# A change to a kernel

A Trainium2 kernel in Tile. Each change is traced through the code before it is run; then its result is given, and at the end why.

## The inputs

From the reference program:

~~~python
D_MODEL = 1024
BATCH = 1
SEQ = 128
DEPTH = 1
DEC_BATCH = 1
DEC_SEQ = 2048
PAST_LEN = 128
GRID_W = 64
W_BR = 512
N_BRANCH = 3
H_A = 4
DK = 128
DV = 128
CONV_K = 3
DELTA_CHUNK = 64
G_B = 4
CH_B = W_BR // G_B
CHUNK_B = 128
G_C = 4
CH_C = W_BR // G_C
N_IN = 3 * W_BR + 4 * H_A + 6 * W_BR + N_BRANCH * D_MODEL
EPS = 1e-6
kernel_name = 'hybrid_delta_sgu_fourier_flow_step'
_drawn_inputs = setup_inputs
def setup_inputs(seed: int = 0) -> dict:
    key = jax.random.key(seed)
    ks = jax.random.split(key, 24)
    nrm = lambda k, s: jax.random.normal(k, s, jnp.float32)
    dt = jnp.exp(jax.random.uniform(ks[8], (DEPTH, 2, H_A), jnp.float32) * (np.log(0.1) - np.log(0.001)) + np.log(0.001))
    return {
        'x_prompt': nrm(ks[0], (BATCH, SEQ, D_MODEL)),
        'x_sample': nrm(ks[1], (DEC_BATCH, DEC_SEQ, D_MODEL)),
        'state_delta': 0.5 * nrm(ks[2], (DEC_BATCH, DEPTH, 2, H_A, DK, DV)),
        'c': nrm(ks[3], (DEC_BATCH, D_MODEL)),
        'c_ctx': nrm(ks[4], (D_MODEL,)),
        'ln_g': 1.0 + 0.05 * nrm(ks[5], (DEPTH, D_MODEL)),
        'w_ada': 0.5 * D_MODEL ** -0.5 * nrm(ks[6], (DEPTH, D_MODEL, 3 * D_MODEL)),
        'b_ada': 0.02 * nrm(ks[7], (DEPTH, 3 * D_MODEL)),
        'w_in': D_MODEL ** -0.5 * nrm(ks[9], (DEPTH, D_MODEL, N_IN)),
        'conv_w': CONV_K ** -0.5 * nrm(ks[10], (DEPTH, CONV_K, 3 * W_BR)),
        'a_log': jnp.log(jax.random.uniform(ks[11], (DEPTH, 2, H_A), jnp.float32, 1.0, 16.0)),
        'dt_bias': dt + jnp.log(-jnp.expm1(-dt)),
        'o_norm_g': 1.0 + 0.05 * nrm(ks[12], (DEPTH, DV)),
        'sgu_norm_g': 1.0 + 0.05 * nrm(ks[13], (DEPTH, W_BR)),
        'w_spatial': CHUNK_B ** -0.5 * nrm(ks[14], (DEPTH, G_B, CHUNK_B, CHUNK_B)),
        'b_spatial': 1.0 + 0.02 * nrm(ks[15], (DEPTH, G_B, CHUNK_B)),
        'w_branch': W_BR ** -0.5 * nrm(ks[16], (DEPTH, N_BRANCH, W_BR, D_MODEL)),
        'w_out': D_MODEL ** -0.5 * nrm(ks[17], (DEPTH, D_MODEL, D_MODEL)),
        'final_g': 1.0 + 0.05 * nrm(ks[18], (D_MODEL,)),
    }
def setup_inputs(seed=0):
    import zlib
    import numpy as np
    out = dict(_drawn_inputs(seed))
    spreads = {}
    factors = {'state_delta': 4.312, 'o_norm_g': 8.0, 'sgu_norm_g': 8.0, 'b_spatial': 8.0}
    for name, (base, spread) in spreads.items():
        noise = np.random.default_rng([zlib.crc32(name.encode()), seed]).standard_normal(out[name].shape)
        drawn = base * np.exp(spread * noise) if base else spread * noise
        out[name] = __import__('jax').numpy.asarray(drawn.astype(out[name].dtype))
    for name, factor in factors.items():
        out[name] = (out[name] * factor).astype(out[name].dtype)
    return out
~~~

## The kernel

This version passes the check below. Parts that the changes do not touch are left out, as marked.

~~~python
import math
from contextlib import ExitStack
import numpy as np
import concourse.bass as bass
import concourse.tile as tile
from concourse import mybir
from concourse._compat import with_exitstack
F32 = mybir.dt.float32
F16 = mybir.dt.float16
I32 = mybir.dt.int32
BF16 = mybir.dt.bfloat16
AF = mybir.ActivationFunctionType
ALU = mybir.AluOpType
PSUM = bass.MemoryType.PSUM
DRAM = bass.MemoryType.DRAM
AX = mybir.AxisListType
P = 128
D = 1024
KT = 8
NS = 2048
NP = 128
NTOK = NS + NP
NCH = NTOK // P
H = 4
WB = 512
EPS = 1e-6
C_QKV, C_BD, C_ZA, C_U, C_V, C_ZB, C_XC, C_ZC, C_G = 0, 1536, 1552, 2064, 2576, 3088, 3600, 4112, 4624
QUOTA = 2.0
FS = 4096.0
TBS = [(0, 512), (512, 512), (1024, 512), (1536, 512), (2048, 128)]
_CONSTS = [
    ("ident", P), ("ones", P), ("tri_f", P), ("tri_b", P), ("neg_f", P), ("neg_b", P),
    ("m1f", 2), ("m1b", 2), ("m2f", 1), ("m2b", 1), ("bm", 4),
    ("dft2", P), ("dftcs", 2 * P), ("dftms", P),
    ("rc", P), ("rms", P), ("rmc", P), ("rxa", P), ("rxb", P),
]
_COFF = {}
_n = 0
for _name, _w in _CONSTS:
    _COFF[_name] = (_n, _n + _w)
    _n += _w
_CW = _n
_CF = _COFF["dft2"][0]
def _const_array():
# ... lines 45 to 63 left out
    f = np.zeros((64, 64))
    for n_, (kind, k) in enumerate(planes):
        ang = 2 * np.pi * (c * k % 64) / 64
        f[:, n_] = (np.cos(ang) if kind == "c" else np.sin(ang)) / 8.0
    d2 = np.zeros((P, 64, 2))
    for r in range(2):
# ... lines 70 to 78 left out
    def bd(ms):
        m = np.zeros((P, P))
        for n_, x in enumerate(ms):
            m[n_ * 32:(n_ + 1) * 32, n_ * 32:(n_ + 1) * 32] = x
        return m
    out["rc"] = bd([C32] * 4)
    out["rms"] = bd([-S32] * 4)
    out["rmc"] = bd([-C32] * 4)
    out["rxa"] = bd([C32, -S32, -S32, -S32])
    out["rxb"] = bd([-S32, -C32, -C32, -C32])
    return np.ascontiguousarray(np.concatenate([out[n_] for n_, _ in _CONSTS], 1).astype(np.float32))
class _W:
    pass
@with_exitstack
def hybrid_flow_kernel(ctx: ExitStack, tc: tile.TileContext, x_prompt, x_sample, state_delta, c, c_ctx, ln_g, w_ada,
# ... lines 94 to 96 left out
    V, A, G, PE, SY = nc.vector, nc.scalar, nc.gpsimd, nc.tensor, nc.sync
    uid = [0]
    def nm(s):
        uid[0] += 1
        return f"{s}_{uid[0]}"
    def pool(stack, name, bufs, **kw):
        return stack.enter_context(tc.tile_pool(name=name, bufs=bufs, **kw))
    def sb(pl, shape, tag, dt=F32, bufs=None):
        kw = {} if bufs is None else {"bufs": bufs}
        return pl.tile(list(shape), dt, tag=tag, name=nm(tag), **kw)
    cp = pool(ctx, "cp", 1)
    xnp = pool(ctx, "xnp", 1)
    wp = pool(ctx, "wp", 2)
    drp = pool(ctx, "drp", 1, space=DRAM)
    ps_mm = pool(ctx, "ps_mm", 3, space=PSUM)
    ps_d = pool(ctx, "ps_d", 3, space=PSUM)
    ps_x = pool(ctx, "ps_x", 2, space=PSUM)
    ep = pool(ctx, "ep", 2)
    def bank(pl, shape, tag="b"):
        return pl.tile(list(shape), F32, tag=tag, name=nm(tag))
    def dram(name, shape, dt=F32):
        return drp.tile(list(shape), dt, tag=name, name=name)
    cst = sb(cp, [P, _CF], "cst")
    SY.dma_start(cst, consts[:, 0:_CF])
    K = {n_: cst[:, a:b] for n_, (a, b) in _COFF.items() if b <= _CF}
# ... lines 122 to 126 left out
    def mm(out, l, r, start=True, stop=True):
        PE.matmul(out, l, r, start=start, stop=stop)
    def rsqrt(out, ss, mul, w):
        G.tensor_scalar(out, ss, mul, EPS, ALU.mult, ALU.add)
        G.tensor_tensor(out, out, mhalf.to_broadcast([P, w]), ALU.pow)
    def scales(ss, pl, tag):
        ps = bank(ps_x, [P, 1])
        sb16 = sb(pl, [P, 1], tag + "b", BF16)
        V.tensor_copy(sb16, ss)
        mm(ps, ones16, sb16)
        t = sb(pl, [P, 4], tag)
        V.tensor_copy(t[:, 0:1], ps)
        h = t[:, 3:4].bitcast(I32)
        V.tensor_scalar(h, t[:, 0:1].bitcast(I32), 24, None, ALU.logical_shift_right)
        V.tensor_scalar(t[:, 1:2].bitcast(I32), h, -8388608.0, 204.0 * 8388608, ALU.mult, ALU.add)
        V.tensor_scalar(t[:, 2:3].bitcast(I32), h, 8388608.0, 50.0 * 8388608, ALU.mult, ALU.add)
        return t[:, 1:2], t[:, 2:3]
    def load_w(src, nkt, cols=P, hi=None, lo=None, tag="w", bufs=5):
        w = _W()
        st = sb(wp, [P, nkt, cols], "wst", bufs=2)
        SY.dma_start(st, src.rearrange("(k p) c -> p k c", p=P))
        w.hi = sb(wp, [P, nkt, cols], tag + "hi", F16, bufs=bufs) if hi is None else hi
        w.lo = sb(wp, [P, nkt, cols], tag + "lo", F16, bufs=bufs) if lo is None else lo
        ss = sb(wp, [P, 1], "wss", bufs=4)
        A.activation(w.lo, st, AF.Square, accum_out=ss)
        s, inv = scales(ss, wp, "wsc")
        A.activation(w.hi, st, AF.Copy, scale=s)
        V.scalar_tensor_tensor(w.lo, st, s, w.hi, ALU.mult, ALU.subtract)
        w.inv = sb(wp, [P, 1], "winv", bufs=10)
        V.tensor_mul(w.inv, inv, isx)
        return w
    xh = sb(xnp, [P, KT, NTOK], "xh", F16)
    xl = sb(xnp, [P, KT, NTOK], "xl", F16)
    def gemm_T(ps, w, c0, rh, rl, nkt=KT, start=True, stop=True):
        for k in range(nkt):
            mm(ps, w.hi[:, k, c0:c0 + P], rh[:, k, :], start and k == 0, False)
            mm(ps, w.hi[:, k, c0:c0 + P], rl[:, k, :], False, False)
            mm(ps, w.lo[:, k, c0:c0 + P], rh[:, k, :], False, stop and k == nkt - 1)
    def gemm_N(ps, lh, ll, w, c0, n, nkt=KT):
        for k in range(nkt):
            mm(ps, lh[:, k, :], w.hi[:, k, c0:c0 + n], k == 0, False)
            mm(ps, lh[:, k, :], w.lo[:, k, c0:c0 + n], False, False)
            mm(ps, ll[:, k, :], w.hi[:, k, c0:c0 + n], False, k == nkt - 1)
    w_in_, w_ada_, b_ada_ = w_in[0], w_ada[0], b_ada[0]
    xs_, xp_ = x_sample[0], x_prompt[0]
    def xrows(t0, n):
        return xs_[t0:t0 + n, :] if t0 < NS else xp_[t0 - NS:t0 - NS + n, :]
    wlist = []
# ... lines 175 to 178 left out
        for db in range(KT):
# ... lines 180 to 182 left out
    def fetch(upto):
        while len(wdone) < min(upto, len(wlist)):
            src, nkt, tag, bufs = wlist[len(wdone)]
            wdone.append(load_w(src, nkt, tag=tag, bufs=bufs))
    def getw(n=1, ahead=0):
        i = wnext[0]
        wnext[0] += n
        fetch(i + n + ahead)
        r = wdone[i:i + n]
        return r[0] if n == 1 else r
    def ahead(n):
        fetch(wnext[0] + n)
    class Pace:
        def __init__(self):
            self.gen, self.acc, self.quota = None, 0.0, 1.0
        def start(self, gen, quota):
            self.gen, self.acc, self.quota = gen, 0.0, quota
        def tick(self, us):
            self.acc += us
            while self.gen is not None and self.acc >= self.quota:
                self.acc -= self.quota
                if next(self.gen, 0) == 0:
                    self.gen = None
        def drain(self):
            while self.gen is not None:
                if next(self.gen, 0) == 0:
                    self.gen = None
    pace = Pace()
    NPRM = 65
# ... lines 212 to 235 left out
        st = sb(p0p, [P, KT, 256], "ast", bufs=3)
        SY.dma_start(st, w_ada_[:, blk * 256:(blk + 1) * 256].rearrange("(k p) c -> p k c", p=P))
        ps = bank(ps_d, [2, 256])
# ... lines 239 to 252 left out
    V.tensor_add(bss[:, 2:3], bss[:, 0:1], bss[:, 1:2])
    sx, isx = scales(bss[:, 2:3], cp, "xsc")
    V.tensor_scalar(ms, ms, sx, None, ALU.mult)
    V.tensor_scalar(sh, sh, sx, None, ALU.mult)
    szD = dram("sz", [H, P, NTOK])
    zaw = getw(4)
    for t0, tn in TBS:
        g = 0 if t0 < NS else 1
        nt = tn // P
        xt = sb(p0p, [P, nt, D], "xt")
        SY.dma_start(xt, xrows(t0, tn).rearrange("(j p) d -> p j d", p=P))
        jk = sb(p0p, [P, D], "jk", F16, bufs=1)
        xss = sb(p0p, [P, nt], "xss")
        for j in range(nt):
            A.activation(jk, xt[:, j, :], AF.Square, accum_out=xss[:, j:j + 1])
        rs = sb(p0p, [P, nt], "rs")
        rsqrt(rs, xss, 1.0 / D, nt)
        for j in range(nt):
            V.tensor_scalar(xt[:, j, :], xt[:, j, :], rs[:, j:j + 1], None, ALU.mult)
        for k in range(KT):
# ... lines 273 to 276 left out
            V.tensor_scalar(t, ps, ms[:, k, g:g + 1], sh[:, k, g:g + 1], ALU.mult, ALU.add)
            A.copy(xh[:, k, t0:t0 + tn], t)
            G.tensor_tensor(xl[:, k, t0:t0 + tn], t, xh[:, k, t0:t0 + tn], ALU.subtract)
        for g in range(4):
            ps = bank(ps_mm, [P, tn])
            gemm_T(ps, zaw[g], 0, xh[:, :, t0:t0 + tn], xl[:, :, t0:t0 + tn])
            sg = sb(ep, [P, tn], "sg", bufs=4)
            A.activation(sg, ps, AF.Sigmoid, scale=zaw[g].inv)
            V.scalar_tensor_tensor(sg, ps, zaw[g].inv, sg, ALU.mult, ALU.mult)
            SY.dma_start(szD[g, :, t0:t0 + tn], sg)
    p0.close()
    ahead(2)
    LP = NTOK + 4
    dps = ExitStack()
    dp = pool(dps, "dp", 1, side="right")
    dsh = [P, 2, NCH, H]
    beta, eg, egl, ed, neg = [sb(dp, dsh, n_) for n_ in ("beta", "eg", "egl", "ed", "neg")]
    decD = [dram(f"dec{t}", [P, 2, WB]) for t in range(NCH)]
    qkvD = dram("qkv", [12, P, LP - 2])
    dl = ExitStack()
    dq = pool(dl, "dqa", 1, side="right")
    a1 = ExitStack()
    a1p = pool(a1, "a1p", 2)
    def decays():
        bdw = load_w(w_in_[:, C_BD:C_BD + 16], KT, 16)
# ... lines 302 to 305 left out
        for d in range(2):
            A.activation(beta[:, d], pbv[:, 0, d], AF.Sigmoid, scale=bdw.inv)
        yield 1
        NH = 2 * NCH * H
        dec = sb(a1p, [P, 2, NCH, H], "dec", bufs=1)
        for d in range(2):
            V.tensor_scalar(dec[:, d], pbv[:, 1, d], bdw.inv, None, ALU.mult)
        dtb = sb(a1p, [P, 2, H], "dtb", bufs=1)
        al = sb(a1p, [P, 2, H], "al", bufs=1)
        SY.dma_start(dtb, dt_bias.rearrange("o d h -> o (d h)").to_broadcast([P, 8]).rearrange("p (d h) -> p d h", d=2))
        SY.dma_start(al, a_log.rearrange("o d h -> o (d h)").to_broadcast([P, 8]).rearrange("p (d h) -> p d h", d=2))
        A.activation(al, al, AF.Exp)
        for d in range(2):
            V.tensor_tensor(dec[:, d], dec[:, d], dtb[:, d, :].rearrange("p (o h) -> p o h", o=1).to_broadcast([P, NCH, H]), ALU.add)
        flat = lambda t: t.rearrange("p d c h -> p (d c h)")
        e0 = sb(a1p, [P, NH], "e0", bufs=1)
        V.scalar_tensor_tensor(e0, flat(dec), -1.0, flat(dec), ALU.mult, ALU.max)
        A.activation(e0, e0, AF.Exp, scale=-1.0)
        e1 = sb(a1p, [P, NH], "e1", bufs=1)
        V.tensor_scalar(e1, e0, 1.0, None, ALU.add)
# ... lines 326 to 336 left out
        for d in range(2):
            V.scalar_tensor_tensor(gg[:, d], e2.rearrange("p (d c h) -> p d c h", d=2, h=H)[:, d], -1.0,
                                   al[:, d, :].rearrange("p (o h) -> p o h", o=1).to_broadcast([P, NCH, H]), ALU.mult, ALU.mult)
        pg = bank(ps_d, [P, 2, NH])
        HN = NH // 2
# ... lines 342 to 347 left out
        A.activation(flat(egl), pg[:, 1, :], AF.Exp)
        V.tensor_tensor(flat(ed), pg[:, 1, :], flat(gam), ALU.subtract)
        A.activation(flat(ed), flat(ed), AF.Exp)
        V.tensor_scalar(flat(neg), flat(eg), -1.0, None, ALU.mult)
# ... lines 352 to 355 left out
            PE.transpose(pt, flat(gam)[:, d * HN:(d + 1) * HN], ident)
            gr = sb(a1p, [HN, P], "gr", bufs=1)
            V.tensor_copy(gr, pt)
            SY.dma_start(gamR[d], gr)
        for t in range(NCH):
            row = sb(dq, [P, 2, H, P], "dc")
            for d in range(2):
                SY.dma_start(row[:, d], gamR[d, t * H:(t + 1) * H, :].rearrange("h (o i) -> o h i", o=1).to_broadcast([P, H, P]))
            for d in range(2):
                for h in range(H):
                    V.scalar_tensor_tensor(row[:, d, h, :], row[:, d, h, :], gam[:, d, t, h:h + 1], K["neg_f" if d == 0 else "neg_b"], ALU.subtract, ALU.min)
            yield 1
            A.activation(row, row, AF.Exp)
            SY.dma_start(decD[t], row.rearrange("p d h i -> p d (h i)"))
            yield 1
    pace.start(decays(), 5.0)
    for ct in range(12):
        w = getw(1, 2)
        for half in range(1):
            raw = sb(a1p, [P, LP], "raw")
            G.memset(raw[:, 0:1], 0.0)
            G.memset(raw[:, NS + 1:NS + 3], 0.0)
            G.memset(raw[:, LP - 1:LP], 0.0)
            for t0, tn in TBS:
                ps = bank(ps_mm, [P, tn])
                gemm_T(ps, w, 0, xh[:, :, t0:t0 + tn], xl[:, :, t0:t0 + tn])
                o = t0 + 1 if t0 < NS else t0 + 3
                A.activation(raw[:, o:o + tn], ps, AF.Copy, scale=w.inv)
                pace.tick(tn / 100)
            y = sb(a1p, [P, LP - 2], "cy")
            V.tensor_scalar(y, raw[:, 0:LP - 2], convw(0, ct), None, ALU.mult)
            V.scalar_tensor_tensor(y, raw[:, 1:LP - 1], convw(1, ct), y, ALU.mult, ALU.add)
            V.scalar_tensor_tensor(y, raw[:, 2:LP], convw(2, ct), y, ALU.mult, ALU.add)
            A.activation(raw[:, 1:LP - 1], y, AF.Sigmoid)
            G.tensor_tensor(y, y, raw[:, 1:LP - 1], ALU.mult)
            SY.dma_start(qkvD[ct], y)
    pace.drain()
    a1.close()
    qkT = [dram(f"qkT{t}", [P, 2, WB]) for t in range(NCH)]
    kvD = [dram(f"kv{t}", [P, 2, WB]) for t in range(NCH)]
    nD = [[dram(f"n{d}_{t}", [P, 2, WB], F16) for t in range(NCH)] for d in range(2)]
    qkD = [[dram(f"qk{d}_{t}", [P, WB]) for t in range(NCH)] for d in range(2)]
    ofD = [dram(f"of{t}", [P, WB]) for t in range(NCH)]
    obD = [dram(f"br{n}", [4, P, NTOK]) for n in range(3)]
    oss = [sb(cp, [P, 20], f"oss{n}") for n in range(3)]
    GROUPS = [list(range(0, 4)), list(range(4, 8)), list(range(8, 12)), list(range(12, 16)), [16]]
    ndD = [dram(f"nd{g}", [2, P, len(ts), H, 32]) for g, ts in enumerate(GROUPS)]
    eD = [dram(f"ei{g}", [2, P, len(ts), H, P], F16) for g, ts in enumerate(GROUPS)]
    e32D = [dram(f"es{g}", [2, P, len(ts), H, 32]) for g, ts in enumerate(GROUPS)]
    hs = lambda h: slice(h * P, (h + 1) * P)
    def chunk_off(t):
        return t * P if t < 16 else NS + 2
    def bc(col, n):
        return col.rearrange("p (h o) -> p h o", o=1).to_broadcast([P, H, n])
    def h3(ap):
        return ap.rearrange("p (h x) -> p h x", h=H)
    def prep(g, ci, t):
        tok = sb(dq, [P, 2, WB], "tok")
        qn = sb(dq, [P, WB], "qn")
        ss = sb(dq, [P, 2, H], "ss2", bufs=2)
        for part in range(3):
            ps = bank(ps_d, [P, WB])
# ... lines 418 to 424 left out
            sq = sb(dq, [P, WB], "sq")
            A.activation(sq, ps, AF.Square)
            V.tensor_reduce(ss[:, part, :], h3(sq), AX.X, ALU.add)
            G.tensor_scalar(ss[:, part, :], ss[:, part, :], EPS, None, ALU.add)
            G.tensor_tensor(ss[:, part, :], ss[:, part, :], mhalf.to_broadcast([P, H]), ALU.pow)
            if part == 0:
                G.tensor_scalar(ss[:, 0, :], ss[:, 0, :], P ** -0.5, None, ALU.mult)
            V.tensor_tensor(h3(qn if part == 0 else tok[:, 0, :]), h3(ps), bc(ss[:, part, :], P), ALU.mult)
            yield 1
        SY.dma_start(kvD[t], tok)
        T = sb(dq, [P, 2, WB], "T")
        for part in range(2):
            ps = bank(ps_d, [P, WB])
            for h in range(H):
                PE.transpose(ps[:, hs(h)], (qn if part == 0 else tok[:, 0, :])[:, hs(h)], ident)
            A.copy(T[:, part, :], ps)
        SY.dma_start(qkT[t], T)
# ... lines 442 to 444 left out
        ps = bank(ps_d, [P, WB])
# ... lines 446 to 448 left out
        for d in range(2):
# ... lines 450 to 452 left out
            for B in range(4):
                G.tensor_copy(nd[32 * B:32 * B + 32, d], h3(n_)[32 * B:32 * B + 32, :, 32 * B:32 * B + 32])
            n16 = sb(dq, [P, 2, WB], "n16", F16, bufs=2)
            A.activation(n16[:, 0, :], n_, AF.Copy, scale=FS)
            V.scalar_tensor_tensor(n16[:, 1, :], n_, FS, n16[:, 0, :], ALU.mult, ALU.subtract)
            SY.dma_start(nD[d][t], n16)
            yield 1
        SY.dma_start(ndD[g][:, :, ci].rearrange("d p h i -> p d h i"), nd)
        ps = bank(ps_d, [P, WB])
# ... lines 462 to 468 left out
    def base_inverse(g):
        nt = len(GROUPS[g])
        nb = 4 * nt
        X = sb(dq, [P, 2048], "XB")[:, 0:1024]
        E = sb(dq, [P, 1024], "E")
        tmp = sb(dq, [P, 1024], "Et")
        if nt < 4:
            V.memset(X, 0.0)
            V.memset(tmp, 0.0)
        b3 = lambda t_: t_.rearrange("p (j i) -> p j i", j=32)
        blk = lambda t_, d, B: b3(t_[d * 64 + B * 16:d * 64 + B * 16 + nb, :])
        for d in range(2):
            for B in range(4):
                SY.dma_start(blk(X if d == 0 else tmp, d, B), ndD[g][d, 32 * B:32 * B + 32].rearrange("j t h i -> (t h) j i"))
        V.tensor_copy(b3(X[64:P, :]), tmp[64:P, :].rearrange("p (i j) -> p j i", j=32))
        G.memset(E, 0.0)
        G.memset(E[:, 0:1024:33], 1.0)
        X3, E3 = b3(X), b3(E)
        for k in range(31, 0, -1):
            n_ = 32 - k
            t3 = tmp[:, 0:k * n_].rearrange("p (j i) -> p j i", j=k)
            V.tensor_tensor(t3, X3[:, 0:k, k:k + 1].to_broadcast([P, k, n_]), E3[:, k:k + 1, k:32].to_broadcast([P, k, n_]), ALU.mult)
            V.tensor_tensor(E3[:, 0:k, k:32], E3[:, 0:k, k:32], t3, ALU.subtract)
            if k % 2 == 0:
                yield 1
        V.tensor_copy(b3(tmp), E.rearrange("p (i j) -> p j i", j=32))
        yield 1
        e16 = sb(dq, [P, 32, 2, 2, 32], "XB", F16)
        for w_, src in enumerate((E, tmp)):
            A.activation(e16[:, :, w_, 0, :], b3(src), AF.Copy, scale=FS)
            V.scalar_tensor_tensor(e16[:, :, w_, 1, :], b3(src), FS, e16[:, :, w_, 0, :], ALU.mult, ALU.subtract)
        yield 1
        for d in range(2):
# ... lines 502 to 507 left out
    def level(d, t):
# ... lines 509 to 516 left out
        R = sb(dq, [P, WB], "R", bufs=2)
# ... lines 518 to 526 left out
        def mm3(out, l, r):
            mm(out, l[0], r[0], True, False)
            mm(out, l[0], r[1], False, False)
            mm(out, l[1], r[0], False, True)
        nl = lambda h: (n_[:, 0, hs(h)], n_[:, 1, hs(h)])
        sub = lambda t_, h, b: (t_[:, 0, h, :, b, :], t_[:, 1, h, :, b, :])
        ps = bank(ps_d, [P, H, 64])
        for h in range(H):
            mm3(ps[:, h].rearrange("p (a c) -> p a c", a=2), nl(h), sub(T16, h, b0))
        Q = sb(dq, [P, 2, H, 64], "Q", F16)
# ... lines 537 to 567 left out
        ps = bank(ps_d, [P, H, 64])
        for h in range(H):
            mm3(ps[:, h], nl(h), half(T16, h, a0))
        Q = sb(dq, [P, 2, H, 64], "Q", F16)
# ... lines 572 to 576 left out
        ps = bank(ps_d, [64, H, 64])
# ... lines 578 to 581 left out
    def scan_dir(d):
        order = [16] + (list(range(16)) if d == 0 else list(range(15, -1, -1)))
        lev = level(d, order[0])
        for R in lev:
            yield 1
        S = None
        for s_, t in enumerate(order):
            nlev = level(d, order[s_ + 1]) if s_ < 16 else iter(())
            R2 = next(nlev, None)
            kT_ = sb(dq, [P, WB], "sk", bufs=2)
            kn_ = sb(dq, [P, WB], "skn")
            v_ = sb(dq, [P, WB], "sv", bufs=2)
            qk_ = sb(dq, [P, WB], "sqk")
            if S is not None:
                qT_ = sb(dq, [P, WB], "sq_")
                SY.dma_start(kT_, qkT[t][:, 1, :])
            SY.dma_start(v_, kvD[t][:, 1, :])
            SY.dma_start(kn_, kvD[t][:, 0, :])
            if S is not None:
                SY.dma_start(qT_, qkT[t][:, 0, :])
            SY.dma_start(qk_, qkD[d][t])
            for h in range(H):
                G.tensor_scalar(kn_[:, hs(h)], kn_[:, hs(h)], ed[:, d, t, h:h + 1], None, ALU.mult)
            if S is not None:
                ps = bank(ps_d, [P, WB])
                for h in range(H):
# ... lines 608 to 619 left out
            S2 = None
            if not last:
                ps = bank(ps_d, [P, WB])
                for h in range(H):
                    mm(ps[:, hs(h)], kn_[:, hs(h)], u[:, hs(h)])
                S2 = sb(dq, [P, WB], "S", bufs=2)
                if S is not None:
                    for h in range(H):
                        V.scalar_tensor_tensor(S2[:, hs(h)], S[:, hs(h)], egl[:, d, t, h:h + 1], ps[:, hs(h)], ALU.mult, ALU.add)
                else:
                    A.copy(S2, ps)
                    SY.dma_start(new_state[0, 0, d].rearrange("h k v -> k h v"), h3(S2))
                next(nlev, None)
                yield 1
            o = sb(dq, [P, WB], "o")
            if S is not None:
                ps = bank(ps_d, [P, WB])
                for h in range(H):
                    mm(ps[:, hs(h)], qT_[:, hs(h)], S[:, hs(h)])
                for h in range(H):
                    A.activation(o[:, hs(h)], ps[:, hs(h)], AF.Copy, scale=eg[:, d, t, h:h + 1])
            ps = bank(ps_d, [P, WB])
            for h in range(H):
                mm(ps[:, hs(h)], qk_[:, hs(h)], u[:, hs(h)])
            if S is not None:
                V.tensor_tensor(o, o, ps, ALU.add)
            else:
                A.copy(o, ps)
            if s_ == 0:
# ... lines 649 to 653 left out
            if d == 0:
                SY.dma_start(ofD[t], o)
            else:
                finish(t, o)
                yield 1
            S, R = S2, R2
    def finish(t, o):
        of = sb(dq, [P, WB], "of")
        SY.dma_start(of, ofD[t])
        G.tensor_tensor(o, o, of, ALU.add)
        A.activation(of, o, AF.Square)
        ss = sb(dq, [P, H], "oss")
        V.tensor_reduce(ss, h3(of), AX.X, ALU.add)
        rsqrt(ss, ss, 1.0 / P, H)
        V.tensor_tensor(h3(o), h3(o), bc(ss, P), ALU.mult)
        ps = bank(ps_d, [P, WB])
        for h in range(H):
            PE.transpose(ps[:, hs(h)], o[:, hs(h)], ident)
        SY.dma_start(h3(of), szD[:, :, t * P:(t + 1) * P].rearrange("h p t -> p h t"))
        V.scalar_tensor_tensor(o, ps, ong, of, ALU.mult, ALU.mult)
        A.activation(of, o, AF.Square, accum_out=oss[0][:, t:t + 1])
        SY.dma_start(obD[0][:, :, t * P:(t + 1) * P].rearrange("h p t -> p h t"), h3(o))
    def delta():
        nonlocal dq
        for g, ts in enumerate(GROUPS):
            for ci, t in enumerate(ts):
                yield from prep(g, ci, t)
            yield from base_inverse(g)
        dl.close()
        dq = pool(dl, "dqb", 1, side="right")
        for d in range(2):
            yield from scan_dir(d)
        dl.close()
        dps.close()
    pace.start(delta(), QUOTA)
    def gate_unit(n, g, ti, w, src):
        t0, tn = TBS[ti]
        ps = bank(ps_mm, [P, tn])
        gemm_T(ps, w, 0, xh[:, :, t0:t0 + tn], xl[:, :, t0:t0 + tn])
        sg = sb(ep, [P, tn], "sg", bufs=4)
        A.activation(sg, ps, AF.Sigmoid, scale=w.inv)
        V.scalar_tensor_tensor(sg, ps, w.inv, sg, ALU.mult, ALU.mult)
        o = sb(ep, [P, tn], "st", bufs=3)
        G.tensor_tensor(o, sg, src, ALU.mult)
        A.activation(sg, o, AF.Square, accum_out=oss[n][:, g * 5 + ti:g * 5 + ti + 1])
        SY.dma_start(obD[n][g, :, t0:t0 + tn], o)
        pace.tick(tn / 100)
    vsD = dram("vs", [4, P, NTOK])
    bs = ExitStack()
    bp = pool(bs, "bp", 2)
    bsp = sb(bp, [P, 4, P], "bsp", bufs=1)
    SY.dma_start(bsp, b_spatial[0].rearrange("g (o p) -> o g p", o=1).to_broadcast([P, 4, P]))
    vw = getw(4, 1)
    wsT = sb(bp, [P, 4, P], "wsT", bufs=1)
    wsn = sb(bp, [P, 4, P], "vn")
    SY.dma_start(wsn, w_spatial[0].rearrange("g p q -> p g q"))
    ps = bank(ps_x, [P, 4, P])
    for g in range(4):
        PE.transpose(ps[:, g, :], wsn[:, g, :], ident)
    V.tensor_copy(wsT, ps)
    vinv = sb(bp, [P, 4], "vinv", bufs=1)
    for i in range(4):
        V.tensor_copy(vinv[:, i:i + 1], vw[i].inv)
    for t in range(NCH):
        ps = bank(ps_mm, [P, 4, P])
        for i in range(4):
            gemm_N(ps[:, i, :], xh[:, :, t * P:(t + 1) * P], xl[:, :, t * P:(t + 1) * P], vw[i], 0, P)
        vn = sb(bp, [P, 4, P], "vn")
        V.tensor_tensor(vn, ps, vinv.rearrange("p (i o) -> p i o", o=1).to_broadcast([P, 4, P]), ALU.mult)
        vs = sb(bp, [P, 4, P], "vs")
        ss = sb(bp, [P, 1], "vss")
        A.activation(vs, vn, AF.Square, accum_out=ss)
        rsqrt(ss, ss, 1.0 / WB, 1)
        V.tensor_scalar(vn, vn, ss, None, ALU.mult)
        ps = bank(ps_x, [P, 4, P])
        for g in range(4):
            mm(ps[:, g, :], vn[:, g, :], wsT[:, g, :])
        for g in range(4):
            V.scalar_tensor_tensor(vs[:, g, :], ps[:, g, :], sgug(g), bsp[:, g, :], ALU.mult, ALU.add)
        SY.dma_start(vsD[:, :, t * P:(t + 1) * P].rearrange("g p t -> p g t"), vs)
        pace.tick(5.2)
    bs.close()
    for g in range(4):
        uw, zw = getw(2, 2)
        for ti, (t0, tn) in enumerate(TBS):
            st = sb(ep, [P, tn], "st", bufs=3)
            SY.dma_start(st, vsD[g][:, t0:t0 + tn])
            ps = bank(ps_mm, [P, tn])
            gemm_T(ps, uw, 0, xh[:, :, t0:t0 + tn], xl[:, :, t0:t0 + tn])
            V.scalar_tensor_tensor(st, ps, uw.inv, st, ALU.mult, ALU.mult)
            pace.tick(tn / 100)
            gate_unit(1, g, ti, zw, st)
    fs = ExitStack()
    fp = pool(fs, "fp", 1)
    cf = sb(fp, [P, _CW - _CF], "cf")
    SY.dma_start(cf, consts[:, _CF:_CW])
    for n_, (a, b) in _COFF.items():
        if a >= _CF:
            K[n_] = cf[:, a - _CF:b - _CF]
    for g in range(4):
        xw, zw = getw(2, 2)
        for gh in range(1):
            yT = sb(fp, [P, NTOK], "yT", bufs=1)
            Y1 = sb(fp, [P, 64, 32], "Y1")
            for t in range(NCH):
                ps = bank(ps_mm, [P, P])
                gemm_N(ps, xh[:, :, t * P:(t + 1) * P], xl[:, :, t * P:(t + 1) * P], xw, 0, P)
                xc = sb(fp, [P, P], "xc", bufs=3)
                A.activation(xc, ps, AF.Copy, scale=xw.inv)
                if t < 16:
                    ps = bank(ps_x, [P, 64, 2])
                    mm(ps.rearrange("p a b -> p (a b)"), xc, K["dft2"])
                    V.tensor_copy(Y1[:, :, 2 * t:2 * t + 2], ps)
                else:
                    ps = bank(ps_x, [P, 2 * P])
                    mm(ps, xc, K["dftcs"])
                    yp = sb(fp, [P, 2 * P], "yp")
                    V.tensor_copy(yp, ps)
                    ps = bank(ps_x, [P, P])
                    mm(ps, K["dftcs"][:, 0:P], yp[:, 0:P], True, False)
                    mm(ps, K["dftms"], yp[:, P:2 * P], False, True)
                    A.copy(yT[:, NS:NTOK], ps)
                pace.tick(1.5)
            U = sb(fp, [P, 64, 32], "U")
            for q4 in range(4):
                pu = bank(ps_mm, [P, 4, P])
                for qq in range(4):
                    pl = q4 * 4 + qq
                    ps = bank(ps_x, [P, 2 * P])
                    mm(ps, Y1[:, pl * 4:pl * 4 + 4, :].rearrange("p a r -> p (a r)"), K["dftcs"])
                    X2 = sb(fp, [P, 2 * P], "X2", bufs=3)
                    (A.copy if qq % 2 else V.tensor_copy)(X2, ps)
                    ca, cb = ("rc", "rms") if pl < 8 else (("rxa", "rxb") if pl == 8 else ("rms", "rmc"))
                    mm(pu[:, qq, :], X2[:, 0:P], K[ca], True, False)
                    mm(pu[:, qq, :], X2[:, P:2 * P], K[cb], False, True)
                pace.tick(3.5)
                A.copy(U[:, q4 * 16:(q4 + 1) * 16, :].rearrange("p a r -> p (a r)"), pu.rearrange("p a r -> p (a r)"))
            yv = yT[:, 0:NS].rearrange("p (r k) -> p k r", k=64)
            V.tensor_tensor(yv[:, 1:32, :], U[:, 1:32, :], U[:, 33:64, :], ALU.add)
            G.tensor_tensor(yv[:, 63:32:-1, :], U[:, 1:32, :], U[:, 33:64, :], ALU.subtract)
            V.tensor_copy(yv[:, 0:1, :], U[:, 0:1, :])
            V.tensor_copy(yv[:, 32:33, :], U[:, 32:33, :])
            for ti, (t0, tn) in enumerate(TBS):
                gate_unit(2, g, ti, zw, yT[:, t0:t0 + tn])
    fs.close()
    mD = dram("mrg", [KT, P, NTOK])
    HALVES = [(0, 1024, TBS[0:2]), (1024, 1152, TBS[2:])]
    def branch_pair(n, big, cols):
        ss = sb(ep, [P, 1], "bss2")
        V.tensor_reduce(ss, oss[n][:, 0:cols], AX.X, ALU.add)
        s, inv = scales(ss, ep, "bsc")
        o16 = sb(big, [P, 2, 4, NTOK], "big", F16)
        for t0, tn in TBS:
            for g in range(0, 4, 2):
                st = sb(big, [P, 2, tn], "mrow", bufs=2)
                SY.dma_start(st, obD[n][g:g + 2, :, t0:t0 + tn].rearrange("g p t -> p g t"))
                A.activation(o16[:, 0, g:g + 2, t0:t0 + tn], st, AF.Copy, scale=s)
                V.scalar_tensor_tensor(o16[:, 1, g:g + 2, t0:t0 + tn], st, s, o16[:, 0, g:g + 2, t0:t0 + tn], ALU.mult, ALU.subtract)
        return o16, inv
    def merge(n, first, cols, each=None, halves=HALVES):
        ms_ = ExitStack()
        big = pool(ms_, "big", 1)
        o16, inv = branch_pair(n, big, cols)
        for db in range(KT):
            gw, bw = getw(2, 2)
            binv = sb(ep, [P, 2], "binv")
            V.tensor_mul(binv[:, 0:1], inv, bw.inv)
            V.tensor_mul(binv[:, 1:2], binv[:, 0:1], sx)
            for h0, hn, tbs in halves:
                mrow = sb(big, [P, hn], "mrow", bufs=2)
                if not first:
                    SY.dma_start(mrow, mD[db][:, h0:h0 + hn])
                for t0, tn in tbs:
                    ps = bank(ps_mm, [P, tn])
                    gemm_T(ps, gw, 0, xh[:, :, t0:t0 + tn], xl[:, :, t0:t0 + tn])
                    sg = sb(ep, [P, tn], "sg", bufs=4)
                    A.activation(sg, ps, AF.Sigmoid, scale=gw.inv)
                    ps = bank(ps_mm, [P, tn])
                    gemm_T(ps, bw, 0, o16[:, 0, :, t0:t0 + tn], o16[:, 1, :, t0:t0 + tn], nkt=4)
                    mr = mrow[:, t0 - h0:t0 - h0 + tn]
                    if first:
                        V.scalar_tensor_tensor(mr, ps, binv[:, 1:2], sg, ALU.mult, ALU.mult)
                    else:
                        V.scalar_tensor_tensor(sg, ps, binv[:, 1:2], sg, ALU.mult, ALU.mult)
                        G.tensor_tensor(mr, mr, sg, ALU.add)
                    pace.tick(tn * 0.015)
                SY.dma_start(mD[db][:, h0:h0 + hn], mrow)
            if each is not None:
                each(db)
        ms_.close()
    gateD = dram("gate", [2, D])
    def gate_row(blk):
        st = sb(wp, [P, KT, P], "wst", bufs=2)
        SY.dma_start(st, w_ada_[:, 2 * D + blk * P:2 * D + (blk + 1) * P].rearrange("(k p) c -> p k c", p=P))
        ps = bank(ps_x, [2, P])
        for k in range(KT):
            mm(ps, scT[:, k, :], st[:, k, :], k == 0, k == KT - 1)
        gr = sb(ep, [2, P], "gr")
        br2 = sb(ep, [2, P], "br2")
        SY.dma_start(br2, b_ada_[None, 2 * D + blk * P:2 * D + (blk + 1) * P].to_broadcast([2, P]))
        V.tensor_add(gr, ps, br2)
        SY.dma_start(gateD[:, blk * P:(blk + 1) * P], gr)
    merge(1, True, 20, gate_row)
    merge(2, False, 20)
    pace.drain()
    orp = pool(ctx, "orp", 1, side="right")
    whi = sb(orp, [P, KT, D], "wohi", F16)
    wlo = sb(orp, [P, KT, D], "wolo", F16)
    winv = sb(orp, [P, KT], "winv8")
    def out_w(i):
        w = load_w(w_out[0][:, i * P:(i + 1) * P], KT, hi=whi[:, :, i * P:(i + 1) * P], lo=wlo[:, :, i * P:(i + 1) * P])
        V.tensor_mul(winv[:, i:i + 1], w.inv, sx)
    merge(0, False, 17, out_w, HALVES[::-1])
    wo = _W()
    wo.hi, wo.lo = whi, wlo
    op = pool(ctx, "op", 2)
    gb = sb(op, [P, 2, D], "gb", bufs=1)
    SY.dma_start(gb, gateD.rearrange("(o g) d -> o g d", o=1).to_broadcast([P, 2, D]))
    fg = sb(op, [P, D], "fg", bufs=1)
    SY.dma_start(fg, final_g[None, :].to_broadcast([P, D]))
    def out_prep(t):
        mt = sb(op, [P, KT, P], "mt", bufs=3)
        SY.dma_start(mt, mD[:, :, t * P:(t + 1) * P].rearrange("k p t -> p k t"))
        mh = sb(op, [P, KT, P], "mh", F16)
        ml = sb(op, [P, KT, P], "ml", F16)
        ss = sb(op, [P, 1], "mss")
        A.activation(ml, mt, AF.Square, accum_out=ss)
        s, inv = scales(ss, op, "msc")
        A.activation(mh, mt, AF.Copy, scale=s)
        V.scalar_tensor_tensor(ml, mt, s, mh, ALU.mult, ALU.subtract)
        inv8 = sb(op, [P, KT], "inv8")
        V.tensor_scalar(inv8, winv, inv, None, ALU.mult)
        xr = sb(op, [P, D], "xr")
        SY.dma_start(xr, xrows(t * P, P))
        return mt, mh, ml, inv8, xr
    order = [16] + list(range(8, 16)) + list(range(8))
    nxt = out_prep(order[0])
    for i_, t in enumerate(order):
        g = 0 if t < 16 else 1
        mt, mh, ml, inv8, xr = nxt
        if i_ < 16:
            nxt = out_prep(order[i_ + 1])
        hh = sb(op, [P, D], "hh")
        G.tensor_tensor(mt, gb[:, g, :].rearrange("p (k x) -> p k x", k=KT), inv8.rearrange("p (k o) -> p k o", o=1).to_broadcast([P, KT, P]), ALU.mult)
        gt = mt.rearrange("p k x -> p (k x)")
        for i in range(2):
            cs = slice(i * 512, (i + 1) * 512)
            ps = bank(ps_mm, [P, 512])
            gemm_N(ps, mh, ml, wo, i * 512, 512)
            V.tensor_tensor(hh[:, cs], ps, gt[:, cs], ALU.mult)
            G.tensor_tensor(hh[:, cs], hh[:, cs], xr[:, cs], ALU.add)
        ss2 = sb(op, [P, 1], "hss")
        A.activation(xr, hh, AF.Square, accum_out=ss2)
        rsqrt(ss2, ss2, 1.0 / D, 1)
        V.scalar_tensor_tensor(hh, hh, ss2, fg, ALU.mult, ALU.mult)
        SY.dma_start(y_sample[0, t * P:(t + 1) * P, :] if t < 16 else y_prompt[0], hh)
_INS = ['x_prompt', 'x_sample', 'state_delta', 'c', 'c_ctx', 'ln_g', 'w_ada', 'b_ada', 'w_in', 'conv_w', 'a_log',
        'dt_bias', 'o_norm_g', 'sgu_norm_g', 'w_spatial', 'b_spatial', 'w_branch', 'w_out', 'final_g']
_OUTS = [((1, NP, D), 'float32'), ((1, NS, D), 'float32'), ((1, 1, 2, H, P, P), 'float32')]
def kernel(**inputs):
    import numpy as _np
    import concourse.bacc as _bacc
    import concourse.tile as _tile
    from concourse import mybir as _mybir
    from concourse.bass_utils import run_bass_kernel_spmd as _run
    nc = _bacc.Bacc("TRN2", target_bir_lowering=False, num_devices=1)
    arrays, args = {}, []
    for name in _INS + ["consts"]:
        a = _const_array() if name == "consts" else _np.ascontiguousarray(inputs[name])
        arrays[f"in_{name}_dram"] = a
        args.append(nc.dram_tensor(f"in_{name}_dram", a.shape, _mybir.dt.from_np(a.dtype), kind="ExternalInput").ap())
    for i, (shape, dtype) in enumerate(_OUTS):
        dt = _mybir.dt.from_np(_np.dtype(dtype))
        args.append(nc.dram_tensor(f"out_{i}_dram", shape, dt, kind="ExternalOutput").ap())
    with _tile.TileContext(nc, schedule_with_timeline_sim=True) as tc:
        hybrid_flow_kernel(tc, *args)
    r = _run(nc, [arrays], core_ids=[0])
    return tuple(r.results[0][f"out_{i}_dram"] for i in range(len(_OUTS)))
~~~

## The check

Each version is built for the chip and then run in the instruction-level simulator with its race detector on. The run must end, and the outputs must be finite and agree with the reference within bounds. A version can fail by a data race, a semaphore race, a deadlock, NaN or inf, wrong values, a read of memory that it has not written, or a refusal by the build. The simulator fills memory that was never written with NaN and refuses most reads of bytes that still belong to an earlier tile. Tile gives a tile its slot at its first write; tiles of one tag take their slots in the order in which the code first writes them, while other ready work may be reordered; a deadlock over slots is found when the kernel is built.

## Change 1, to the kernel above

~~~diff
--- before.py
+++ after.py
@@ -25,7 +25,7 @@
 WB = 512
 EPS = 1e-6
 C_QKV, C_BD, C_ZA, C_U, C_V, C_ZB, C_XC, C_ZC, C_G = 0, 1536, 1552, 2064, 2576, 3088, 3600, 4112, 4624
-QUOTA = 2.0
+QUOTA = 1.7
 FS = 4096.0
 TBS = [(0, 512), (512, 512), (1024, 512), (1536, 512), (2048, 128)]
 _CONSTS = [
@@ -368,7 +368,7 @@
             A.activation(row, row, AF.Exp)
             SY.dma_start(decD[t], row.rearrange("p d h i -> p d (h i)"))
             yield 1
-    pace.start(decays(), 5.0)
+    pace.start(decays(), 1.2)
     for ct in range(12):
         w = getw(1, 2)
         for half in range(1):
@@ -380,7 +380,8 @@
                 ps = bank(ps_mm, [P, tn])
                 gemm_T(ps, w, 0, xh[:, :, t0:t0 + tn], xl[:, :, t0:t0 + tn])
                 o = t0 + 1 if t0 < NS else t0 + 3
-                A.activation(raw[:, o:o + tn], ps, AF.Copy, scale=w.inv)
+                with tc.high_priority():
+                    A.activation(raw[:, o:o + tn], ps, AF.Copy, scale=w.inv)
                 pace.tick(tn / 100)
             y = sb(a1p, [P, LP - 2], "cy")
             V.tensor_scalar(y, raw[:, 0:LP - 2], convw(0, ct), None, ALU.mult)
@@ -691,8 +692,10 @@
         ps = bank(ps_mm, [P, tn])
         gemm_T(ps, w, 0, xh[:, :, t0:t0 + tn], xl[:, :, t0:t0 + tn])
         sg = sb(ep, [P, tn], "sg", bufs=4)
-        A.activation(sg, ps, AF.Sigmoid, scale=w.inv)
-        V.scalar_tensor_tensor(sg, ps, w.inv, sg, ALU.mult, ALU.mult)
+        with tc.high_priority():
+            A.activation(sg, ps, AF.Sigmoid, scale=w.inv)
+        with tc.high_priority():
+            V.scalar_tensor_tensor(sg, ps, w.inv, sg, ALU.mult, ALU.mult)
         o = sb(ep, [P, tn], "st", bufs=3)
         G.tensor_tensor(o, sg, src, ALU.mult)
         A.activation(sg, o, AF.Square, accum_out=oss[n][:, g * 5 + ti:g * 5 + ti + 1])
@@ -719,7 +722,8 @@
         for i in range(4):
             gemm_N(ps[:, i, :], xh[:, :, t * P:(t + 1) * P], xl[:, :, t * P:(t + 1) * P], vw[i], 0, P)
         vn = sb(bp, [P, 4, P], "vn")
-        V.tensor_tensor(vn, ps, vinv.rearrange("p (i o) -> p i o", o=1).to_broadcast([P, 4, P]), ALU.mult)
+        with tc.high_priority():
+            V.tensor_tensor(vn, ps, vinv.rearrange("p (i o) -> p i o", o=1).to_broadcast([P, 4, P]), ALU.mult)
         vs = sb(bp, [P, 4, P], "vs")
         ss = sb(bp, [P, 1], "vss")
         A.activation(vs, vn, AF.Square, accum_out=ss)
@@ -740,7 +744,8 @@
             SY.dma_start(st, vsD[g][:, t0:t0 + tn])
             ps = bank(ps_mm, [P, tn])
             gemm_T(ps, uw, 0, xh[:, :, t0:t0 + tn], xl[:, :, t0:t0 + tn])
-            V.scalar_tensor_tensor(st, ps, uw.inv, st, ALU.mult, ALU.mult)
+            with tc.high_priority():
+                V.scalar_tensor_tensor(st, ps, uw.inv, st, ALU.mult, ALU.mult)
             pace.tick(tn / 100)
             gate_unit(1, g, ti, zw, st)
     fs = ExitStack()
@@ -759,7 +764,8 @@
                 ps = bank(ps_mm, [P, P])
                 gemm_N(ps, xh[:, :, t * P:(t + 1) * P], xl[:, :, t * P:(t + 1) * P], xw, 0, P)
                 xc = sb(fp, [P, P], "xc", bufs=3)
-                A.activation(xc, ps, AF.Copy, scale=xw.inv)
+                with tc.high_priority():
+                    A.activation(xc, ps, AF.Copy, scale=xw.inv)
                 if t < 16:
                     ps = bank(ps_x, [P, 64, 2])
                     mm(ps.rearrange("p a b -> p (a b)"), xc, K["dft2"])
@@ -798,22 +804,22 @@
     fs.close()
     mD = dram("mrg", [KT, P, NTOK])
     HALVES = [(0, 1024, TBS[0:2]), (1024, 1152, TBS[2:])]
-    def branch_pair(n, big, cols):
+    ms_ = ExitStack()
+    big = pool(ms_, "big", 1)
+    def branch_pair(n, cols, halves):
         ss = sb(ep, [P, 1], "bss2")
         V.tensor_reduce(ss, oss[n][:, 0:cols], AX.X, ALU.add)
         s, inv = scales(ss, ep, "bsc")
         o16 = sb(big, [P, 2, 4, NTOK], "big", F16)
-        for t0, tn in TBS:
+        for t0, tn in [tb for hv in halves for tb in hv[2]]:
             for g in range(0, 4, 2):
                 st = sb(big, [P, 2, tn], "mrow", bufs=2)
                 SY.dma_start(st, obD[n][g:g + 2, :, t0:t0 + tn].rearrange("g p t -> p g t"))
                 A.activation(o16[:, 0, g:g + 2, t0:t0 + tn], st, AF.Copy, scale=s)
                 V.scalar_tensor_tensor(o16[:, 1, g:g + 2, t0:t0 + tn], st, s, o16[:, 0, g:g + 2, t0:t0 + tn], ALU.mult, ALU.subtract)
         return o16, inv
-    def merge(n, first, cols, each=None, halves=HALVES):
-        ms_ = ExitStack()
-        big = pool(ms_, "big", 1)
-        o16, inv = branch_pair(n, big, cols)
+    def merge(n, first, cols, each=None, halves=HALVES, mid=None):
+        o16, inv = branch_pair(n, cols, halves)
         for db in range(KT):
             gw, bw = getw(2, 2)
             binv = sb(ep, [P, 2], "binv")
@@ -827,20 +833,24 @@
                     ps = bank(ps_mm, [P, tn])
                     gemm_T(ps, gw, 0, xh[:, :, t0:t0 + tn], xl[:, :, t0:t0 + tn])
                     sg = sb(ep, [P, tn], "sg", bufs=4)
-                    A.activation(sg, ps, AF.Sigmoid, scale=gw.inv)
+                    with tc.high_priority():
+                        A.activation(sg, ps, AF.Sigmoid, scale=gw.inv)
                     ps = bank(ps_mm, [P, tn])
                     gemm_T(ps, bw, 0, o16[:, 0, :, t0:t0 + tn], o16[:, 1, :, t0:t0 + tn], nkt=4)
                     mr = mrow[:, t0 - h0:t0 - h0 + tn]
                     if first:
-                        V.scalar_tensor_tensor(mr, ps, binv[:, 1:2], sg, ALU.mult, ALU.mult)
+                        with tc.high_priority():
+                            V.scalar_tensor_tensor(mr, ps, binv[:, 1:2], sg, ALU.mult, ALU.mult)
                     else:
-                        V.scalar_tensor_tensor(sg, ps, binv[:, 1:2], sg, ALU.mult, ALU.mult)
+                        with tc.high_priority():
+                            V.scalar_tensor_tensor(sg, ps, binv[:, 1:2], sg, ALU.mult, ALU.mult)
                         G.tensor_tensor(mr, mr, sg, ALU.add)
                     pace.tick(tn * 0.015)
                 SY.dma_start(mD[db][:, h0:h0 + hn], mrow)
+                if mid is not None and db == KT - 1:
+                    mid(h0)
             if each is not None:
                 each(db)
-        ms_.close()
     gateD = dram("gate", [2, D])
     def gate_row(blk):
         st = sb(wp, [P, KT, P], "wst", bufs=2)
@@ -863,7 +873,22 @@
     def out_w(i):
         w = load_w(w_out[0][:, i * P:(i + 1) * P], KT, hi=whi[:, :, i * P:(i + 1) * P], lo=wlo[:, :, i * P:(i + 1) * P])
         V.tensor_mul(winv[:, i:i + 1], w.inv, sx)
-    merge(0, False, 17, out_w, HALVES[::-1])
+    def out_prep(t, pl, tag):
+        mt = sb(pl, [P, KT, P], tag, bufs=2)
+        SY.dma_start(mt, mD[:, :, t * P:(t + 1) * P].rearrange("k p t -> p k t"))
+        mh = sb(orp, [P, KT, P], "mh", F16, bufs=2)
+        ml = sb(orp, [P, KT, P], "ml", F16, bufs=2)
+        ss = sb(orp, [P, 1], "mss", bufs=2)
+        A.activation(ml, mt, AF.Square, accum_out=ss)
+        s, inv = scales(ss, orp, "msc")
+        A.activation(mh, mt, AF.Copy, scale=s)
+        V.scalar_tensor_tensor(ml, mt, s, mh, ALU.mult, ALU.subtract)
+        inv8 = sb(orp, [P, KT], "inv8", bufs=3)
+        V.tensor_scalar(inv8, winv, inv, None, ALU.mult)
+        return mh, ml, inv8
+    pre = []
+    merge(0, False, 17, out_w, HALVES[::-1], lambda h0: pre.append(out_prep(16, big, "mrow")) if h0 else None)
+    ms_.close()
     wo = _W()
     wo.hi, wo.lo = whi, wlo
     op = pool(ctx, "op", 2)
@@ -871,36 +896,25 @@
     SY.dma_start(gb, gateD.rearrange("(o g) d -> o g d", o=1).to_broadcast([P, 2, D]))
     fg = sb(op, [P, D], "fg", bufs=1)
     SY.dma_start(fg, final_g[None, :].to_broadcast([P, D]))
-    def out_prep(t):
-        mt = sb(op, [P, KT, P], "mt", bufs=3)
-        SY.dma_start(mt, mD[:, :, t * P:(t + 1) * P].rearrange("k p t -> p k t"))
-        mh = sb(op, [P, KT, P], "mh", F16)
-        ml = sb(op, [P, KT, P], "ml", F16)
-        ss = sb(op, [P, 1], "mss")
-        A.activation(ml, mt, AF.Square, accum_out=ss)
-        s, inv = scales(ss, op, "msc")
-        A.activation(mh, mt, AF.Copy, scale=s)
-        V.scalar_tensor_tensor(ml, mt, s, mh, ALU.mult, ALU.subtract)
-        inv8 = sb(op, [P, KT], "inv8")
-        V.tensor_scalar(inv8, winv, inv, None, ALU.mult)
+    order = [16] + list(range(8, 16)) + list(range(8))
+    nxt = pre[0]
+    for i_, t in enumerate(order):
+        g = 0 if t < 16 else 1
+        mh, ml, inv8 = nxt
         xr = sb(op, [P, D], "xr")
         SY.dma_start(xr, xrows(t * P, P))
-        return mt, mh, ml, inv8, xr
-    order = [16] + list(range(8, 16)) + list(range(8))
-    nxt = out_prep(order[0])
-    for i_, t in enumerate(order):
-        g = 0 if t < 16 else 1
-        mt, mh, ml, inv8, xr = nxt
         if i_ < 16:
-            nxt = out_prep(order[i_ + 1])
+            nxt = out_prep(order[i_ + 1], op, "mt")
         hh = sb(op, [P, D], "hh")
-        G.tensor_tensor(mt, gb[:, g, :].rearrange("p (k x) -> p k x", k=KT), inv8.rearrange("p (k o) -> p k o", o=1).to_broadcast([P, KT, P]), ALU.mult)
-        gt = mt.rearrange("p k x -> p (k x)")
+        gt = sb(op, [P, KT, P], "gt")
+        G.tensor_tensor(gt, gb[:, g, :].rearrange("p (k x) -> p k x", k=KT), inv8.rearrange("p (k o) -> p k o", o=1).to_broadcast([P, KT, P]), ALU.mult)
+        gt = gt.rearrange("p k x -> p (k x)")
         for i in range(2):
             cs = slice(i * 512, (i + 1) * 512)
             ps = bank(ps_mm, [P, 512])
             gemm_N(ps, mh, ml, wo, i * 512, 512)
-            V.tensor_tensor(hh[:, cs], ps, gt[:, cs], ALU.mult)
+            with tc.high_priority():
+                V.tensor_tensor(hh[:, cs], ps, gt[:, cs], ALU.mult)
             G.tensor_tensor(hh[:, cs], hh[:, cs], xr[:, cs], ALU.add)
         ss2 = sb(op, [P, 1], "hss")
         A.activation(xr, hh, AF.Square, accum_out=ss2)
~~~

### Trace

1. The hunks in order.
- `QUOTA` goes 2.0 → 1.7, and the `decays()` quota 5.0 → 1.2. This moves generator steps relative to the main code (`ps_d`, `a1p`, right-side pools).
- `tc.high_priority()` wraps the PSUM evacuations in the conv loop, `gate_unit` (A and V), the `vn` product, the `uw` product, `xc`, the merge sigmoid and products, and the final `hh` product. Operands are unchanged.
- Pool `big` is opened once before the merges and closed by `ms_.close()` after the third. `branch_pair` takes `halves` and fills `o16` in that order.
- `merge` gains `mid`, called with `h0` after the `mD` store when `db == KT - 1`.
- `out_prep` moves before merge 0, with `mh`, `ml`, `mss`, `msc`, `inv8` in `orp` and `mt` in a pool and tag given by the caller. Tile 16 uses `big`, tag `"mrow"`.
- The output loop loads `xr` itself, and a new tile `gt` (`op`, 2 buffers) replaces reuse of `mt`.

2. Quotas. Could a generator reach a buffer before its producer is coded? `decays` starts at the same place and its inputs precede it. With quota 1.2, one tick of 5.12 gives four steps. The conv loop ticks 21.76 per `ct`, 261 in all, and any remainder is run by `pace.drain()` before `a1.close()`. `delta()` starts after that drain and runs in the same internal order. The second drain stands before `orp` opens, so the right-side pools are closed first. Parts of `decays`, `prep`, `base_inverse`, `level` and `scan_dir` are left out; nothing printed there depends on the quota.

3. High priority. Does it drop an ordering? Each wrapped instruction still reads its own `ps`, which the preceding matmuls write, and in `gate_unit` the V product reads `sg` from the A sigmoid. These are tracked tile dependencies, so priority changes only the choice among ready work. The Trainium skill does not say how the priority is weighed. No cycle appears, since every wrapped reader follows its producers in the code.

4. Persistent `big`. `o16` has one slot of 2·4·2176·2 = 34816 bytes. Merge 2's first write of `o16` waits for merge 1's last `bw` matmul. Does that matmul need something issued later? Merge 1's `mrow` tiles all come before merge 2's `st` tiles in the code, so their slots are requested first, and each is freed by its store. The chain ends.

5. Reversed `o16` fill. For merge 0, `HALVES[::-1]` gives blocks 1024, 1536, 2048, then 0, 512. All five blocks are filled for g = 0 and 2, so every column is written. `oss[0][:, 0:17]` is read as before.

6. Early `out_prep(16, big, "mrow")`: the `mD` read. At `db = 7` the first half is `h0 = 1024`, so the lambda is truthy and calls `out_prep`. The DMA reads `mD[:, :, 2048:2176]`. Rows 0 to 6 were stored on earlier trips, and row 7 by the `SY.dma_start(mD[db][:, h0:h0 + hn], mrow)` directly before `mid`. Columns 1024 to 2175 cover the range. Is the DRAM order safe on one queue? Same-queue DMA order is no guarantee, but `mD` is a Tile DRAM tile, and its write-then-read is a tracked dependency with a semaphore. This read is closed.

7. The slot for `mt`: `[P, 8, 128]` F32 is 4096 bytes in a tag sized by 1152·4 = 4608. It takes the slot after the current `mrow`; the `h0 = 0` `mrow` takes the next. `mt` is freed after its A and V readers, which need only `scales` on `ps_x`. No cycle.

8. The `winv` read. Who has written all eight columns when `V.tensor_scalar(inv8, winv, inv, None, ALU.mult)` is reached for tile 16? The only writer is `V.tensor_mul(winv[:, i:i + 1], w.inv, sx)` in `out_w(i)`, called through `each(db)`. In `merge`, `each(db)` stands after the whole `for h0, hn, tbs in halves` loop.
- Trip `db = 0`: both halves, then `out_w(0)` writes column 0.
- Trip `db = 3`: both halves, then column 3.
- Trip `db = 7`: half 1024, then `mid(1024)` → `out_prep(16)`, then half 0, `mid(0)` doing nothing, then `out_w(7)` writes column 7.

At the early call, columns 0 to 6 exist and column 7 has no writer. `winv` is a fresh `orp` tile with no memset.

9. Could scheduling place `out_w(7)` first? The read of `winv` precedes the column 7 write in the code, so Tile records a write-after-read edge: the write must wait for the read. The fault is therefore the same on every schedule. The bytes are either never written or left by the right-side pools `dp` and `dqb`. No line writes column 7 under this tile beforehand.

10. Consequence, were execution to go on: `inv8[:, 7]` scales `gt` for k = 7, hence prompt output columns 896 to 1023, as NaN or garbage. The read itself comes earlier.

11. Remaining places. `mh` and `ml` have two slots, for the current and next tile. `inv8` has three. `msc` has one slot, whose readers finish within each `out_prep`. `xr` is loaded before use. `gt` is written by G from SBUF operands only, which is legal. Space: `orp` gains about 8.2 KB. `op` loses one `mt` (4096) plus `mh` and `ml` (8192) and gains `gt` (8192). Net growth is about 4 KB in the last phase, and the total cannot be formed because pool lines are left out.

12. Weighing: slots, DRAM order and priorities close. The one certain fault is `winv[:, 7:8]`, read in the early `out_prep(16)` ahead of its only writer and fixed in that order by dependency tracking. A build refusal over space is possible but unsupported. The forecast is a refused read of unwritten or stale memory, with NaN in the output as the less likely label.

Verdict before the run: it reads memory that it has not written, or goes out of bounds (chance of passing: 3 in 100).

### Result

The version read memory that it had not written, or went out of bounds.

~~~text
RuntimeError: Attempt to read data for sbuf tensor winv8_3267_22753 (id: 2109) accessed memory that's potentially conflicting with
  - o_2810_19441 (line 106, id: 1809)
~~~

## Trying a fix

Steps 8 and 9 found it: `winv8_3267` is `winv`, whose column 7 `out_prep(16)` reads before `out_w(7)`; the bytes still belong to `o_2810`, `scan_dir`'s tile `o`. Line 106, given for `o`, is likely the allocation in `sb`. Calling `each(db)` before the halves supplies the writer.

~~~diff
--- before.py
+++ after.py
@@ -826,4 +826,6 @@
             V.tensor_mul(binv[:, 0:1], inv, bw.inv)
             V.tensor_mul(binv[:, 1:2], binv[:, 0:1], sx)
+            if each is not None:
+                each(db)
             for h0, hn, tbs in halves:
                 mrow = sb(big, [P, hn], "mrow", bufs=2)
@@ -850,6 +852,4 @@
                 if mid is not None and db == KT - 1:
                     mid(h0)
-            if each is not None:
-                each(db)
     gateD = dram("gate", [2, D])
     def gate_row(blk):
~~~

`out_w(7)` now precedes `mid(1024)`, so all eight `winv` columns are written before the early read. `out_w` and `gate_row` need nothing from their trip's halves. Each trip of the last merge takes at most three `winv` slots of ten, and the two `wst` slots are freed by their own readers. No tile is added, so the space total stays. A second fault in the output loop could have been hidden, but its slots and writers close when traced. Chance of passing: 90 in 100.

The patched version passed the check.

The run confirms that tracing `out_w(7)` before `mid(1024)` closes the refused read, and that nothing behind it fails; the patched version was not run on a chip. The patch cures the fault and keeps the early `out_prep`. It gives up the old place of `gate_row` and of the first seven `out_w` calls, which needed no move: calling `out_w(7)` just before `mid(1024)`, and each other `each(db)` after its halves as before, should also do, though untested.

## Why change 1 failed

A read depends only on writes that stand before it in the code, and the simulator refuses most reads of bytes that still belong to an earlier tile. The second half is the check's stated rule, which speaks of most reads. The first follows from Tile's tracking of accesses in the order of the code, as step 9 used it. Before the change, `out_prep` was called only after the whole of merge 0, so all eight `out_w` calls preceded it. By the code a chip would be harmed: `inv8[:, 7:8]` for the prompt tile would come from stale data.

The trace in hindsight. Step 8 decided it, by running `db = 7` and finding seven columns written, and step 9 fixed the order through the write-after-read edge. Step 10 is false in "hence prompt output columns 896 to 1023": `A.activation(xr, hh, AF.Square, accum_out=ss2)` sums all 1024 columns, and `rsqrt` then gives the scale of the whole row, so every column of `y_prompt` is affected. The result settles step 9's either-or: the bytes belonged to an earlier tile. The patched version builds, so the space doubt of steps 11 and 12, which rested on pool lines left out, is closed. It keeps the quotas, the priorities, the persistent `big`, the reversed `o16` fill and the early `out_prep(16, big, "mrow")`, and its pass supports steps 2 to 7 without testing any hunk alone.

To carry over. When a preparation step is moved inside a loop that still fills a table column by column, list every column it reads and check that each column's writer, the last trip's included, comes before it in the code.
